# A change to a kernel

A Trainium2 kernel in raw Bass. Each change is traced through the code before it is run; then its result is given, and at the end why.

## The inputs

From the reference program:

~~~python
D_MODEL = 2048
BATCH = 1
SEQ = 256
DEPTH = 1
N_HEADS = 16
QK_NOPE_DIM = 128
QK_ROPE_DIM = 64
QK_HEAD_DIM = QK_NOPE_DIM + QK_ROPE_DIM
V_HEAD_DIM = 128
Q_LORA_RANK = 512
KV_LORA_RANK = 512
ROPE_THETA = 10000.0
Q_BLOCK = 128
POOL_WINDOWS = (2, 4, 8, 16)
POOL_GROUPS = 4
POOL_GROUP_DIM = D_MODEL // 8
POOL_WIDTH = POOL_GROUPS * POOL_GROUP_DIM
N_BRANCHES = 2
D_FF = (8 * D_MODEL + 3 * 256 - 1) // (3 * 256) * 256
EPS = 1e-6
IN_SPLITS = (Q_LORA_RANK, KV_LORA_RANK, QK_ROPE_DIM, POOL_WIDTH, N_BRANCHES * D_MODEL)
D_IN = sum(IN_SPLITS)
CHUNK = 64
SB_HEADS = 8
SB_HEAD_DIM = 128
SB_WIDTH = SB_HEADS * SB_HEAD_DIM
SGU_GROUPS = 8
SGU_GROUP_DIM = 128
SGU_WIDTH = SGU_GROUPS * SGU_GROUP_DIM
SGU_LEN = 128
D_FF_2 = 4 * D_MODEL
IN_COLS = 3 * SB_WIDTH + 2 * SGU_WIDTH + 2 * D_MODEL
_drawn_inputs = setup_inputs
def setup_inputs(seed=0):
    out = dict(first_inputs(seed))
    for name, value in second_inputs(seed + 1).items():
        if name != "x":
            out[name + "_2"] = value
    return out
def setup_inputs(seed=0):
    import zlib
    import numpy as np
    out = dict(_drawn_inputs(seed))
    spreads = {}
    factors = {'attn_norm_g': 4.413,
     'b_gate': 8.0,
     'q_a_norm_g': 8.0,
     'kv_a_norm_g': 8.0,
     'q_norm_g': 8.0,
     'k_norm_g': 8.0,
     'pool_scale': 14.532,
     'ffn_norm_g': 12.816,
     'g_q_2': 200.0,
     'g_k_2': 200.0,
     'sgu_ln_g_2': 38.384,
     'sgu_ln_b_2': 200.0,
     'b_spatial_2': 31.616,
     'g_mix_2': 5.24,
     'g_ff_2': 8.0}
    for name, (base, spread) in spreads.items():
        noise = np.random.default_rng([zlib.crc32(name.encode()), seed]).standard_normal(out[name].shape)
        drawn = base * np.exp(spread * noise) if base else spread * noise
        out[name] = __import__('jax').numpy.asarray(drawn.astype(out[name].dtype))
    for name, factor in factors.items():
        out[name] = (out[name] * factor).astype(out[name].dtype)
    return out
~~~

## The kernel

This version passes the check below. Parts that the changes do not touch are left out, as marked.

~~~python
import numpy as np
import concourse.bass as bass
from concourse import mybir
F32 = mybir.dt.float32
F32R = mybir.dt.float32r
I32 = mybir.dt.int32
ALU = mybir.AluOpType
ACT = mybir.ActivationFunctionType
AX = mybir.AxisListType
P = 128
TOK = 2
S = TOK * P
D = 2048
KC = D // P
N = 512
EPS = 1e-6
Q_RANK, KV_RANK, ROPE, POOL = 512, 512, 64, 1024
# ... lines 18 to 23 left out
COL_KR = COL_KV + KV_RANK
COL_POOL = COL_KR + ROPE
COL_GATE = COL_POOL + POOL
# ... lines 27 to 39 left out
SPLIT = 4
# ... lines 41 to 62 left out
FULL = (KC, N)
# ... lines 64 to 66 left out
KR, KR_END = 2, 3 * KC // 2
PLAN = [
    ("in", 1, [FULL, FULL, (KC, P), FULL, FULL]),
# ... lines 70 to 73 left out
    ("attn_o", 1, [(KC - 4, N)] * 2 + [SHORT] * 2 + [FULL] * 2),
# ... lines 75 to 87 left out
class At:
    def __init__(self, name, i=0):
        gran = panel = 0
        for stage, turns, panels in PLAN:
# ... lines 92 to 94 left out
            gran += turns * sum(sizes)
            panel += turns * len(panels)
        self.i, self.panels = i, panels
        self.gran0, self.panel0 = gran, panel
# ... lines 99 to 101 left out
    def gran(self, p, k=0):
        return self.i * self.per + (self.gran0 + self.starts[p] + k)
    def slot(self, p, k=0):
        return (self.gran0 + self.starts[p] + k) % SPLIT
    def raw_slot(self, p, k=0):
        return (self.gran0 + self.starts[p] + k) // 2 % RAW
    def loads(self, p, k=0):
        gran = self.gran0 + self.starts[p] + k
        return self.i * (16 * self.per // (2 * RAW)) + 16 * (gran // (2 * RAW) + (gran < KR_END))
    def end(self, p):
        return self.gran(p, self.panels[p][0] // 2)
    def panel(self, p):
        return self.i * len(self.panels) + (self.panel0 + p)
    def pair(self, p):
        return (self.panel0 + p) % 2
def two_blocks(nc, x, positions, attn_norm_g, w_in, b_gate, q_a_norm_g, w_q_b, kv_a_norm_g, w_kv_b,
# ... lines 118 to 128 left out
    xres = place("xres", [P, TOK, D])
    lhs_hi = place("lhs_hi", [P, KC, S], F32R)
    lhs_lo = place("lhs_lo", [P, KC, S], F32R)
    raw = place("raw", [P, RAW, 4, N])
    w_hi = place("w_hi", [P, SPLIT, 2, N], F32R)
    w_lo = place("w_lo", [P, SPLIT, 2, N], F32R)
    mix_at = at_byte[0]
    mix = place("mix", [P, TOK, 2 * D])
    tri = place("tri", [P, 2 * P], F32R, mix_at + 4 * (2 * TOK * D - 2 * P))
    act_at = at_byte[0]
    act_t = place("act_t", [P, KC, S])
# ... lines 140 to 150 left out
    gain_t = place("gain_t", [P, KC])
# ... lines 152 to 174 left out
    def part(start, *shape):
        size = int(np.prod(shape))
        ap = arena[:, start:start + size]
        if len(shape) == 2:
            return ap.rearrange("p (a b) -> p a b", a=shape[0])
        if len(shape) == 3:
            return ap.rearrange("p (a b c) -> p a b c", a=shape[0], b=shape[1])
        return ap
    gain = part(0, D)
    pool_x = [part(512, 4, 4 * TOK, 32), part(2560, 4, 4 * TOK, 32)]
    pool_m = [part(1536, 4, 4 * TOK, 32), mix[:, 1, 0:1024].rearrange("p (a n i) -> p a n i", a=4, n=4 * TOK)]
    u_t = mix[:, 0, 0:D].rearrange("p (c s) -> p c s", c=8)
    sums_a = mix[:, 1, 0:D].rearrange("p (c s) -> p c s", c=8)
# ... lines 188 to 194 left out
    v_rows = [xres[:, 0, 1536:2048].rearrange("p (t h d) -> p t h d", t=TOK, h=2), part(1536, TOK, 2, VDIM)]
    p_x = xres[:, 0, 768:1536].rearrange("p (f n i) -> p f n i", f=4, n=6)
# ... lines 197 to 202 left out
    qk_x = xres[:, 0, 0:1536].rearrange("p (f n i) -> p f n i", f=4, n=12)
    qk_m = xres[:, 1, 0:1536].rearrange("p (a n i) -> p a n i", a=4, n=12)
# ... lines 205 to 208 left out
    squares = xres[:, 0, 0:TOK * 2 * QK].rearrange("p (t h d) -> p t h d", t=TOK, h=2)
# ... lines 210 to 216 left out
    gates = part(0, TOK, N)
    first_product = part(1024, N)
    turn_in = part(4096, 4, 4 * TOK, 32)
    turn_out = part(5120, 4, 4 * TOK, 32)
    us_x = part(0, 4, 4 * TOK, 32)
# ... lines 222 to 227 stand in the diff
    HALVED = [r == 3 or kq == 3 for r, f, kq in BLOCKS]
    def pool_moves(n):
        return 16 * sum(8 if HALVED[m] else 16 for m in range(n % 2, n + 1, 2))
    def sp_moves(n):
        return 16 * sum(8 for m in range(n % 2, n + 1, 2) if HALVED[m])
# ... lines 233 to 239 left out
    k_head = mix[:, 1, (SB_HEADS - 1) * N:(SB_HEADS - 1) * N + S]
    v_head = part(1792, TOK, P)
    gain_qk = mix[:, 0, D:2 * D]
    qk_rows = mix[:, 1, D:D + 1024].rearrange("p (a b) -> p a b", a=TOK)
    qk_sq = mix[:, 1, D + 1024:2 * D].rearrange("p (a b) -> p a b", a=TOK)
    ln_g, ln_b = mix[:, 0, 0:SGU], mix[:, 0, SGU:2 * SGU]
    ws_raw = mix[:, 1, 0:1024].rearrange("p (g j) -> p g j", g=GROUPS)
    ws_t = mix[:, 1, 1024:2048].rearrange("p (g i) -> p g i", g=GROUPS)
    kr_raw = act_t[:, 8:16, :].rearrange("p a (b n) -> p (a b) n", n=P)
    w_grp = act_t[:, 8:16, :].rearrange("p (g c) d -> p g c d", g=4)
    gain_rows = act_t[0:KC, 0, 0:P]
    zeros = part(0, P)
    cq_rows = mix[:, :, D:D + N]
    ckv_rows = mix[:, :, D + N:D + 2 * N]
    u_rows = mix[:, :, D + 2 * N:2 * D]
# ... lines 255 to 269 left out
    pairs = [nc.alloc_psum_tensor(f"pair{i}", [P, TOK, N], F32) for i in range(2)]
# ... lines 271 to 274 left out
    sem = nc.alloc_semaphore
# ... lines 276 to 278 left out
    gran_used = sem("gran_used")
    evac_done = sem("evac_done")
    ident_loaded = sem("ident_loaded")
    zeros_ready = sem("zeros_ready")
    x_first = sem("x_first")
# ... lines 284 to 289 stand in the diff
    scaled = sem("scaled")
    loaded = {n: sem("loaded_" + n) for n in (
        "con", "pos", "cols", "cq", "pool", "qk", "bias", "gain", "qk2", "ln", "gain_rows")}
    side_go = sem("side_go")
    bias_used = sem("bias_used")
# ... lines 295 to 298 left out
    lhs_hi_ready = sem("lhs_hi_ready")
# ... lines 300 to 383 left out
    def hid_rows(low, c0):
        return low[:, c0:c0 + 4, :].rearrange("p c (t a i) -> p (c t) a i", t=TOK, a=4)
# ... lines 386 to 403 left out
    with block:
        @block.sync
        def _(sp):
            def load(at, p, w, col, row0=0, groups=None, skipped=0):
                kch, n = at.panels[p]
                for g in range(kch // 4) if groups is None else groups:
                    k = 2 * g
                    sp.wait_ge(lo_ready, at.gran(p, k) + 2 - skipped)
                    rows = w[bass.ds(row0 + g * 4 * P, 4 * P), bass.ds(col, n)]
                    sp.dma_start(raw[:, at.raw_slot(p, k), :, 0:n],
                                 rows.rearrange("(c p) n -> p c n", p=P)
                                 ).then_inc(raw_loaded[at.raw_slot(p, k)], 16)
            def move_half(n):
                sp.wait_ge(row_flipped, n + 1)
                r, f, kq = BLOCKS[n - 2]
                sp.wait_ge(lhs_ready, 8 * f + 2 * kq + 2)
                for f in range(2, 4):
                    for a in range(4):
                        sp.dma_start(turn_t[n % 2][f * 32:(f + 1) * 32, a],
                                     turn_x[n % 2][a * 32:(a + 1) * 32, f]).then_inc(half_moved[n % 2], 16)
            w1, w2 = w_in[0], w_in_2[0]
            at = At("in")
            for b in range(4):
                blk = slice(b * N, (b + 1) * N)
                if b == 0:
                    sp.dma_start(xres[:, 0, blk], x[0, 0:P, blk]).then_inc(x_first, 16)
                    sp.dma_start(xres[:, 1, blk], x[0, P:S, blk]).then_inc(x_loaded[0], 16)
                else:
                    sp.dma_start(xres[:, :, blk], token_rows(x[0])[:, :, blk]).then_inc(x_loaded[b], 16)
                if b < 2:
                    rows = w1[b * 4 * P:(b + 1) * 4 * P, COL_POOL:COL_POOL + N].rearrange("(c p) n -> p c n", p=P)
# ... lines 435 to 442 stand in the diff
            with sp.Fori(0, 2) as i:
                for p in range(2):
                    load(At("pool", i), p, w_pool_o[0], i * (2 * N) + p * N)
            def move_p(u):
                sp.wait_ge(p_flipped, u)
                for f in range(2, 4):
                    for a in range(4):
                        sp.dma_start(p_m[f * 32:(f + 1) * 32, a], p_x[a * 32:(a + 1) * 32, f]
                                     ).then_inc(p_moved_sp, 16)
            def sub(at, p, u, has_values=True):
                load(at, p, w1, u * N + COL_GATE)
# ... lines 454 to 457 left out
            def move_qk(u):
                sp.wait_ge(qk_flipped, u)
                for f in range(2, 4):
                    for a in range(4):
                        sp.dma_start(qk_m[f * 32:(f + 1) * 32, a], qk_x[a * 32:(a + 1) * 32, f]
# ... lines 463 to 466 left out
            with sp.Fori(0, (PAIRS - 4) // 2) as i:
# ... lines 468 to 475 left out
            load(at, 1, w_attn_o[0], N, groups=[0])
            move_p(PAIRS - 1)
            load(at, 1, w_attn_o[0], N, groups=[1, 2])
            for p in range(2):
                load(at, 2 + p, w_attn_o[0], p * N, (KC - 4) * P)
            load(at, 4, w_attn_o[0], 2 * N)
            sp.wait_ge(qk_done, 1)
            sp.wait_ge(av_done, PAIRS - 1)
            sp.dma_start(xres[:, 0, :], x[0, 0:P, :]).then_inc(x_again, 16)
            sp.dma_start(xres[:, 1, 0:1536], x[0, P:S, 0:1536]).then_inc(x_again, 16)
# ... lines 486 to 488 left out
            load(at, 1, w_out[0], N, groups=[0])
            move_half(3)
            load(at, 1, w_out[0], N, groups=[1, 2, 3])
# ... lines 492 to 495 left out
            load(at, 1, w_ffn_up[0], 0, groups=[0])
            move_half(7)
            load(at, 1, w_ffn_up[0], 0, groups=[1, 2, 3])
            def load_unit(at, u, col):
# ... lines 500 to 502 left out
                sp.wait_ge(lo_ready, at.gran(p, k) + 2)
                for w, wide_w, signal in ((0, w_ffn_gate[0], raw_loaded[r]), (1, w_ffn_up[0], up_loaded[r])):
                    rows = wide_w[2 * u * P:(2 * u + 2) * P, bass.ds(col, N)]
                    sp.dma_start(slot[:, :, w, :], rows.rearrange("(c p) n -> p c n", p=P)).then_inc(signal, 16)
# ... lines 507 to 511 left out
            with sp.Fori(0, NB1 - 2) as i:
                ffn_block(At("ffn", i), i)
            ffn_block(At("ffn_last"), NB1 - 2)
            for j in range(4):
                load(At("ffn_last"), 6 + j, w_ffn_down[0], j * N, (NB1 - 1) * N)
                if j == 1:
                    sp.wait_ge(flipped, NB1)
                    sp.wait_ge(moved_taken, NB1 - 1)
                    for f in range(2, 4):
                        for a in range(4):
                            sp.dma_start(turn_out[f * 32:(f + 1) * 32, a],
# ... lines 523 to 525 left out
            load(at, 0, w2, 0, groups=[0])
            for b in range(4):
                load(at, (b + 1) // 4, w2, (b + 1) // 4 * N, groups=[(b + 1) % 4])
                move_half(8 + b)
            load(at, 1, w2, N, groups=[1, 2, 3])
            for p in range(2, 10):
                load(at, p, w2, starts[p // 2] + p % 2 * N)
            with sp.Fori(0, 2) as i:
# ... lines 534 to 539 left out
            with sp.Fori(0, 4) as i:
# ... lines 541 to 544 left out
            load(at, 1, w_out_2[0], N, groups=[0])
            move_half(15)
            load(at, 1, w_out_2[0], N, groups=[1, 2, 3])
# ... lines 548 to 551 left out
            load(at, 1, w_ff1_2[0], N, groups=[0])
            move_half(19)
            load(at, 1, w_ff1_2[0], N, groups=[1, 2, 3])
            def load_wide_unit(at, u, col):
                p, k = unit(u)
                r = at.raw_slot(p, k)
                sp.wait_ge(lo_ready, at.gran(p, k) + 2)
                rows = w_ff1_2[0][2 * u * P:(2 * u + 2) * P, bass.ds(col, 2 * N)]
                sp.dma_start(raw[:, r].rearrange("p (c w) n -> p c (w n)", w=2),
                             rows.rearrange("(c p) n -> p c n", p=P)).then_inc(raw_loaded[r], 16)
# ... lines 562 to 566 left out
            with sp.Fori(0, TURNS2 - 1) as i:
# ... lines 568 to 572 left out
            for j in range(3):
                sp.wait_ge(evac_done, last.panel(6 + j) + 1 + EVAC_CREDIT)
                sp.dma_start(token_rows(out[0])[:, :, j * N:(j + 1) * N],
                             xres[:, :, j * N:(j + 1) * N]).then_inc(out_done, 16)
            for n, (t, c0, c1) in enumerate(TAIL):
                sp.wait_ge(tail_rows, n + 1)
                sp.dma_start(out[0, t * P:(t + 1) * P, c0:c1], xres[:, t, c0:c1]).then_inc(out_done, 16)
            sp.wait_ge(out_done, (3 + len(TAIL)) * 16)
        @block.gpsimd
# ... lines 582 to 587 stand in the diff
            with nc.allow_non_contiguous_dma("a few columns"):
                pool.dma_start(pos_i[:], positions[0].rearrange("(t p) -> p t", p=P)).then_inc(loaded["pos"], 16)
                pool.dma_start(cols[:, 0:8], pool_scale[0].rearrange("g (c p) -> p (g c)", p=P)
                               ).then_inc(loaded["cols"], 16)
                pool.dma_start(cols[:, 8:16], b_spatial_2[0].rearrange("g p -> p g")).then_inc(loaded["cols"], 16)
# ... lines 593 to 602 left out
            pool.wait_ge(lo_ready, At("in").gran(KR, KC // 2 - 1) + 1 + LO_CREDIT)
# ... lines 604 to 611 left out
            nc.gpsimd.memset(mix[:, :, D:2 * D], 1.0).then_inc(mix_ones, 1)
# ... lines 613 to 637 left out
            def move_rows(n):
                pool.wait_ge(row_flipped, n + 1)
                if n >= 2:
                    r, f, kq = BLOCKS[n - 2]
                    pool.wait_ge(lhs_ready, 8 * f + 2 * kq + 2)
# ... lines 643 to 646 left out
            def add_sums(j, b):
# ... lines 648 to 651 left out
                pool.dma_start(xres[:, :, j * N:(j + 1) * N], sums[:, j % 2], accum_op=ALU.add
# ... lines 653 to 695 left out
        def _(act):
            def hi(at, p, k0, k1, after_panel=None):
                for k in range(k0, k1):
                    width = at.panels[p][1] if after_panel is None else after_panel
                    act.wait_ge(raw_loaded[at.raw_slot(p, k)], at.loads(p, k))
                    act.wait_ge(gran_used, at.gran(p, k) + 1)
                    h = (at.gran0 + at.starts[p] + k) % 2
                    nc.scalar.activation(w_hi[:, at.slot(p, k), :, 0:width],
                                         raw[:, at.raw_slot(p, k), 2 * h:2 * h + 2, 0:width],
                                         ACT.Copy).then_inc(hi_ready, 1)
            def panel_done(at, p):
                act.wait_ge(gran_used, at.end(p) + SPLIT)
# ... lines 708 to 710 left out
            def squares_of(b, at=None, p=None):
                if at is not None:
                    act.wait_ge(evac_done, at.panel(p) + 1 + EVAC_CREDIT)
                for t in range(TOK):
                    nc.scalar.activation(mix[:, 1, 2 * D - N:2 * D], xres[:, t, b * N:(b + 1) * N],
# ... lines 716 to 724 left out
            def first_half(b):
                act.wait_ge(raw_first[b], 16)
                act.wait_ge(gran_used, at.gran(0, 2 * b) + 1)
                nc.scalar.activation(w_hi[:, at.slot(0, 2 * b), :, :], raw[:, b, 0:2, :],
                                     ACT.Copy).then_inc(hi_ready, 1)
            def scaled_pieces(kq):
                for p in (2 * kq, 2 * kq + 1):
                    t = p % 2
                    act.wait_ge(scaled, p + 1)
                    nc.scalar.activation(lhs_hi[:, 4 * kq:4 * kq + 4, t * P:(t + 1) * P],
                                         mix[:, t, kq * N:(kq + 1) * N].rearrange("p (c t) -> p c t", c=4),
                                         ACT.Copy).then_inc(lhs_hi_ready, 1)
            def moved_block(n, kq, free):
# ... lines 738 to 740 left out
                act.wait_ge(gran_used, free)
                nc.scalar.activation(hid_rows(lhs_hi, 4 * kq), turn_t[n % 2].rearrange("p a n i -> p n a i"),
                                     ACT.Copy).then_inc(lhs_hi_ready, 2)
            def refill(kq):
                nc.scalar.activation(lhs_hi[:, 4 * kq:4 * kq + 4, :], act_t[:, 4 * kq:4 * kq + 4, :],
                                     ACT.Copy).then_inc(lhs_hi_ready, 1)
            def bridge(r, at, p, nxt, between=None):
                n = 4 * (r - 1)
                for kq in range(2):
                    hi(at, p, 4 + 2 * kq, 6 + 2 * kq)
                    moved_block(n + kq, kq, at.gran(p, 2 * kq + 2) + SPLIT)
                hi(at, p, 8, 12)
                moved_block(n + 2, 2, at.gran(p, 6) + SPLIT)
# ... lines 754 to 756 left out
                moved_block(n + 3, 3, at.gran(p, 8) + SPLIT)
                hi(nxt, 0, 7, 8)
            act.sem_inc(gran_used, SPLIT)
            at = At("in")
            first_half(0)
            scaled_pieces(0)
# ... lines 763 to 781 stand in the diff
            act.drain().then_inc(sines, 1)
            act.wait_ge(x_inv_ready, 1)
            def low_squares(p):
                panel_done(at, p)
                for t in range(TOK):
                    nc.scalar.activation(junk, pairs[at.pair(p)][:, t, :], ACT.Square,
# ... lines 788 to 790 left out
            def hi_kr(k0, k1):
                act.wait_ge(kr_loaded, 16)
                for k in range(k0, k1):
                    act.wait_ge(gran_used, at.gran(KR, k) + 1)
# ... lines 795 to 797 left out
            for p in range(3, 5):
# ... lines 799 to 802 left out
                if p == 3:
                    panel_done(at, 2)
# ... lines 805 to 874 left out
            def attend_e(u):
                act.wait_ge(av_done, u)
                nc.scalar.activation(act_t[:, 2 * u - 2:2 * u, :] if isinstance(u, int) else act_t[:, bass.ds(u * 2 - 2, 2), :],
                                     aux[:, 0, :].rearrange("p (h t) -> p h t", h=2), ACT.Copy
                                     ).then_inc(av_stored, 1)
            def rows_q(at, p, u):
                panel_done(at, p)
                nc.scalar.activation(squares, pairs[at.pair(p)][:, :, 0:2 * QK].rearrange(
                    "p t (h d) -> p t h d", h=2), ACT.Square).then_inc(q_sq, 1)
            def rows_kv(at, p, u, odd):
                panel_done(at, p)
# ... lines 886 to 889 left out
            def sub(at, p, u, has_last, odd, has_values, last=False):
# ... lines 891 to 901 left out
                if last:
                    panel_done(at, p)
# ... lines 904 to 950 left out
            def hid_turn(b, c0=0, first=0, split=False, dst=low_hi):
# ... lines 952 to 956 left out
                nc.scalar.activation(hid_rows(dst, c0), turn_out.rearrange("p a n i -> p n a i"),
                                     ACT.Copy).then_inc(hid_hi_ready, 1)
            def gate_function(at, p, b, func, src):
                panel_done(at, p)
# ... lines 961 to 969 left out
            def hi_seven(at, u, i):
# ... lines 971 to 975 left out
                act.wait_ge(gran_used, at.gran(p, k) + 2)
# ... lines 977 to 1127 left out
            def head2(at, p, head, last=False):
# ... lines 1129 to 1143 left out
                if last:
                    for kq in range(2):
                        act.wait_ge(gran_used, at.gran(p, 2 * kq + 2) + SPLIT)
# ... lines 1147 to 1150 left out
                if last:
                    act.wait_ge(gran_used, at.gran(p, 6) + SPLIT)
# ... lines 1153 to 1155 left out
                for t in range(TOK):
                    nc.scalar.activation(mix[:, t, bass.ds(head * N, N)], pairs[at.pair(p)][:, t, :],
# ... lines 1158 to 1160 left out
                nc.scalar.activation(act_t[:, bass.ds(head + 8, 1), :].rearrange("p a t -> p (a t)"),
# ... lines 1162 to 1244 left out
        def _(dve):
            v = nc.vector
            def lo(at, p, k0, k1, width=None):
                for k in range(k0, k1):
                    n = at.panels[p][1] if width is None else width
                    h = (at.gran0 + at.starts[p] + k) % 2
                    dve.wait_ge(hi_ready, at.gran(p, k) + 1)
                    v.tensor_tensor(w_lo[:, at.slot(p, k), :, 0:n],
                                    raw[:, at.raw_slot(p, k), 2 * h:2 * h + 2, 0:n],
                                    w_hi[:, at.slot(p, k), :, 0:n].bitcast(F32),
                                    ALU.subtract).then_inc(lo_ready, 1)
            def panel_done(at, p):
                dve.wait_ge(gran_used, at.end(p) + SPLIT)
# ... lines 1258 to 1270 left out
            def gained(b):
                c = slice(b * N, (b + 1) * N)
                v.tensor_tensor(mix[:, :, c], xres[:, :, c],
                                gain[:, c].unsqueeze(1).broadcast_to([P, TOK, N]), ALU.mult)
                dve.drain()
            def refill(n_hi, kq):
                dve.wait_ge(lhs_hi_ready, n_hi + kq + 1)
                c = slice(4 * kq, 4 * kq + 4)
                v.tensor_tensor(lhs_lo[:, c, :], act_t[:, c, :], lhs_hi[:, c, :].bitcast(F32),
                                ALU.subtract).then_inc(lhs_ready, 2)
            def flip_rows(n):
# ... lines 1282 to 1285 left out
                kq = BLOCKS[n][2]
                v.transpose(turn_x[n % 2].rearrange("p f n i -> p n f i"),
                            mix[:, :, kq * N:(kq + 1) * N].rearrange("p t (c d) -> p c t d", c=4)
                            ).then_inc(row_flipped, 1)
            def moved_block(n_hi, n, kq):
                dve.wait_ge(lhs_hi_ready, n_hi + 2 * kq + 2)
                v.tensor_tensor(hid_rows(lhs_lo, 4 * kq), turn_t[n % 2].rearrange("p a n i -> p n a i"),
                                hid_rows(lhs_hi, 4 * kq).bitcast(F32), ALU.subtract).then_inc(lhs_ready, 2)
# ... lines 1294 to 1307 left out
            def rope(dst, src, tmp_a, tmp_b, heads):
                def table(t):
                    return t if heads is None else t.unsqueeze(2).broadcast_to([P, TOK, heads, ROPE])
# ... lines 1311 to 1352 left out
            v.memset(k_rope[ROPE:P, 0, :], 0.0)
            v.memset(k_rope[0:ROPE, 1, :], 0.0)
            dve.sem_inc(lo_ready, LO_CREDIT)
            dve.sem_inc(evac_done, EVAC_CREDIT)
            at = At("in")
# ... lines 1358 to 1365 stand in the diff
                                    gain_t[:, 4 * b:4 * b + 4].unsqueeze(2).broadcast_to([P, 4, P]),
                                    ALU.mult).then_inc(scaled, 1)
                for p in (2 * b, 2 * b + 1):
                    t = p % 2
                    dve.wait_ge(lhs_hi_ready, p + 1)
                    v.tensor_tensor(lhs_lo[:, 4 * b:4 * b + 4, t * P:(t + 1) * P],
                                    mix[:, t, b * N:(b + 1) * N].rearrange("p (c t) -> p c t", c=4),
                                    lhs_hi[:, 4 * b:4 * b + 4, t * P:(t + 1) * P].bitcast(F32),
# ... lines 1374 to 1384 stand in the diff
                inverse_root(n_roots, cq_inv, cq_ss, Q_RANK)
                v.tensor_tensor(cq_inv, cq_inv, x_inv, ALU.mult)
                dve.drain()
                for t in range(TOK):
                    ins = v.scalar_tensor_tensor(rows[:, t, :], pairs[at.pair(p)][:, t, :],
# ... lines 1390 to 1399 left out
            def pooled(g, sums, c):
                w = POOL_WINDOWS[g]
                out_t, own = act_t[:, 2 * g:2 * g + 2, :], u_t[:, 2 * g:2 * g + 2, :]
# ... lines 1403 to 1405 left out
                v.tensor_tensor(out_t[:, :, 0:w], part_sums, per_count[:, 0:w].unsqueeze(1).broadcast_to([P, 2, w]),
# ... lines 1407 to 1433 left out
            def lo_kr(k0, k1):
                for k in range(k0, k1):
                    dve.wait_ge(hi_ready, at.gran(KR, k) + 1)
# ... lines 1437 to 1446 left out
            for p in range(1, 5):
                if p == 4:
                    rope_key()
                    sums_first(at)
                elif p == 2:
# ... lines 1452 to 1458 stand in the diff
                                        x_inv[:, t:t + 1], None, ALU.mult)
                        if p == 2:
                            lo_kr(4 + 2 * t, 6 + 2 * t)
                    dve.drain().then_inc(evac_done, 1)
                if p == 2:
                    flip_u(1)
                    rope_tables()
                if p == 4:
                    dve.wait_ge(loaded["cq"], 32)
                    low_norm(3, 1, 1, gain_cq, cq_rows)
# ... lines 1469 to 1475 stand in the diff
            nxt = At("pool")
            lo(nxt, 0, 0, 4)
            for j in range(8):
                dve.wait_ge(low_hi_ready, j // 2 * 2 + 2)
                v.scalar_tensor_tensor(low_lo[:, j, :], aux[:, j // 2, (j % 2) * S:(j % 2 + 1) * S],
                                       cols[:, j:j + 1], low_hi[:, j, :].bitcast(F32),
                                       ALU.mult, ALU.subtract).then_inc(low_ready, 1)
            panel_done(at, 4)
            low_norm(4, 2, 2, gain_ckv, ckv_rows)
            for b, rows in enumerate((cq_rows, ckv_rows)):
                v.transpose(low_x[b].rearrange("p f n i -> p n f i"),
                            rows.rearrange("p t (c d) -> p c t d", c=4)).then_inc(low_flipped, 1)
            with dve.Fori(0, 2) as i:
                at = At("pool", i)
                for p in range(2):
                    lo(at, p, 4, 8)
                    panel_done(at, p)
                    v.tensor_copy(mix[:, :, bass.ds(i * (2 * N) + p * N, N)], pairs[at.pair(p)][:]
# ... lines 1494 to 1500 left out
            def per_head(scales, first, n):
                return scales[:, first:first + 4].rearrange("p (t h) -> p t h", t=TOK).unsqueeze(3).broadcast_to(
                    [P, TOK, 2, n])
            def attend_a(u, between=None):
                v.tensor_tensor(ss[:, 4:8].rearrange("p (t h) -> p t h", t=TOK),
                                ss[:, 4:8].rearrange("p (t h) -> p t h", t=TOK),
                                kr_ss.unsqueeze(2).broadcast_to([P, TOK, 2]), ALU.add)
# ... lines 1508 to 1513 left out
                v.tensor_tensor(k_rope_rows, krr[:].unsqueeze(2).broadcast_to([P, TOK, 2, ROPE]),
                                per_head(inv, 4, ROPE), ALU.mult)
                dve.drain()
            def attend_b(u, has_values=False):
# ... lines 1518 to 1524 left out
                for n, rows in ((0, q_rows), (4, k_rows)):
                    v.transpose(qk_x[:, :, n:n + 4, :].rearrange("p f n i -> p n f i"),
                                rows[:, :, :, 0:NOPE].rearrange("p t h d -> p h t d"))
                for n, rows in ((8, q_rope_rows), (10, k_rope_rows)):
                    v.transpose(qk_x[:, :, n:n + 2, :].rearrange("p f n i -> p n f i"),
                                rows.rearrange("p t h d -> p t (h d)"))
                dve.drain().then_inc(qk_flipped, 1)
            def attend_c(u, between=None):
# ... lines 1533 to 1548 left out
                v.tensor_tensor(probs[:, :, 0:P], probs[:, :, 0:P],
                                row_inv[:, 0:2].unsqueeze(2).broadcast_to([P, 2, P]), ALU.mult)
                v.tensor_tensor(probs[:, :, P:3 * P], probs[:, :, P:3 * P],
                                row_inv[:, 2:4].unsqueeze(2).broadcast_to([P, 2, 2 * P]), ALU.mult)
# ... lines 1553 to 1556 left out
            def sub(at, p, u, has_last, has_values, last=False):
# ... lines 1558 to 1570 left out
                panel_done(at, p)
# ... lines 1572 to 1586 left out
                v.tensor_tensor(q_rows, qp, gain_q.unsqueeze(1).unsqueeze(1).broadcast_to([P, TOK, 2, QK]),
# ... lines 1588 to 1593 left out
                m = mix[:, :, bass.ds(u * N, N)]
# ... lines 1595 to 1600 left out
                v.tensor_tensor(k_rows[:, :, :, 0:NOPE], kp,
                                gain_k[:, 0:NOPE].unsqueeze(1).unsqueeze(1).broadcast_to([P, TOK, 2, NOPE]),
# ... lines 1603 to 1615 left out
            def add_branch(pair, col):
                a = mix[:, :, bass.ds(col + D, N)]
                m = mix[:, :, bass.ds(col, N)]
# ... lines 1619 to 1622 left out
            def add_x(at, p, col, pair=None):
                panel_done(at, p)
                xs = xres[:, :, col:col + N]
                ps = pairs[at.pair(p) if pair is None else pair][:]
                v.tensor_tensor(xs, xs, ps, ALU.add)
# ... lines 1628 to 1639 left out
            panel_done(at, 2)
# ... lines 1641 to 1643 left out
            panel_done(at, 3)
# ... lines 1645 to 1647 left out
            panel_done(at, 4)
            add_branch(at.pair(4), 2 * N)
            flip_rows(2)
            def last_branch():
                panel_done(at, 5)
# ... lines 1653 to 1672 left out
            def hid_turn(b, c0=0, dst=(low_hi, low_lo)):
                dve.wait_ge(hid_hi_ready, b + 1)
                v.tensor_tensor(hid_rows(dst[1], c0), turn_out.rearrange("p a n i -> p n a i"),
                                hid_rows(dst[0], c0).bitcast(F32), ALU.subtract).then_inc(moved_taken, 1)
# ... lines 1677 to 1700 left out
            def lo_blocks(at, u):
                p, k = unit(u)
                dve.wait_ge(hi_ready, at.gran(p, k) + 2)
# ... lines 1704 to 1854 left out
            def qk_norm(p):
# ... lines 1856 to 1864 left out
                rows = qk_rows.rearrange("p t (h d) -> p t h d", h=4)
# ... lines 1866 to 1900 left out
            v.tensor_tensor(vs, vs, ln_g.unsqueeze(1).broadcast_to([P, TOK, SGU]), ALU.mult)
# ... lines 1902 to 1904 left out
            v.tensor_tensor(vs, vs, ln_b.unsqueeze(1).broadcast_to([P, TOK, SGU]), ALU.add)
# ... lines 1906 to 1964 left out
            def mix_turn(at, i):
                m = mix[:, :, bass.ds(i * N, N)]
                panel_done(at, 0)
# ... lines 1968 to 1974 left out
            panel_done(at, 1)
            add_branch(at.pair(1), 0)
            flip_rows(12)
            for i in range(1, 3):
# ... lines 1979 to 1982 left out
                panel_done(at, 1)
# ... lines 1984 to 1986 left out
            def last_mix():
                panel_done(at, 1)
# ... lines 1989 to 2087 left out
                lo(at, 7 + j, 0, 4)
                add_x(at, 6 + j, j * N)
            for n, (t, c0, c1) in enumerate(TAIL):
                dve.wait_ge(tail_mm, n + 1)
                v.tensor_tensor(xres[:, t, c0:c1], xres[:, t, c0:c1], tail_bank[n][:, 0:c1 - c0], ALU.add)
# ... lines 2093 to 2099 stand in the diff
                parts = [(c, t, c0 + 2 * k + c, slice(t * P, (t + 1) * P)) for c in range(2) for t in range(TOK)]
# ... lines 2101 to 2107 stand in the diff
                    nc.tensor.matmul(ps[:, t, 0:n], lo_t[:, ch, tok], w_hi[:, s, c, 0:n], start=False, stop=False)
# ... lines 2109 to 2115 stand in the diff
            def gemm(at, p, left, c0=0, groups=None, ps=None, start=True, stop=True, free=None):
                ps = pairs[at.pair(p)] if ps is None else ps
                kch = at.panels[p][0]
                groups = range(kch // 4) if groups is None else groups
                if free is not None:
                    pe.wait_ge(*free)
                elif groups[0] == 0:
                    bank_free(at, p)
                for g in groups:
                    granule(at, p, 2 * g, left, c0, ps, start, stop)
                    granule(at, p, 2 * g + 1, left, c0, ps, start, stop)
            wide, low = (lhs_hi, lhs_lo), (low_hi, low_lo)
            def turn(dst, src):
                return nc.tensor.transpose(dst, src, ident[0:src.shape[0], :])
            def gemm_after(at, f, n_hi):
                bank_free(at, 0)
                for g in range(4):
                    pe.wait_ge(lhs_hi_ready, n_hi + 2 * g + 2)
                    granule(at, 0, 2 * g, wide, 0, pairs[at.pair(0)], low_part=8 * f + 2 * g + 2)
                    granule(at, 0, 2 * g + 1, wide, 0, pairs[at.pair(0)])
            def x_pieces(kq):
                for p in (2 * kq, 2 * kq + 1):
                    if p == 0:
                        pe.wait_ge(x_first, 16)
                    else:
                        pe.wait_ge(x_loaded[kq], 16)
                    if p == 3:
                        pe.wait_ge(gain_t_ready, 1)
                    if p >= 4:
                        pe.wait_ge(scaled, p - 3)
                    for c in range(4):
                        ins = turn(aux[:, p % 4, c * P:(c + 1) * P],
                                   xres[:, p % 2, (4 * kq + c) * P:(4 * kq + c + 1) * P])
                    ins.then_inc(turned, 1)
# ... lines 2150 to 2156 left out
            nc.tensor.transpose(aux[:, 3, 0:KC], gain_rows, ident[0:KC, 0:KC]).then_inc(gain_turned, 1)
            at = At("in")
            def first_granule(k):
                s = at.slot(0, k)
                ps = pairs[at.pair(0)]
                parts = [(c, t, 2 * k + c, slice(t * P, (t + 1) * P)) for t in range(TOK) for c in range(2)]
                pe.wait_ge(hi_ready, at.gran(0, k) + 1)
                for c, t, ch, tok in parts:
                    if c == 0:
                        pe.wait_ge(lhs_hi_ready, k // 2 * 2 + t + 1)
                    nc.tensor.matmul(ps[:, t, :], lhs_hi[:, ch, tok], w_hi[:, s, c, :], start=ch == 0, stop=False)
                for c, t, ch, tok in parts:
                    if c == 0:
                        pe.wait_ge(lhs_ready, k // 2 * 2 + t + 1)
                    nc.tensor.matmul(ps[:, t, :], lhs_lo[:, ch, tok], w_hi[:, s, c, :], start=False, stop=False)
                pe.wait_ge(lo_ready, at.gran(0, k) + 1 + LO_CREDIT)
                for c, t, ch, tok in parts:
                    mm = nc.tensor.matmul(ps[:, t, :], lhs_hi[:, ch, tok], w_lo[:, s, c, :], start=False,
                                          stop=ch == KC - 1)
                mm.then_inc(gran_used, 1)
# ... lines 2177 to 2187 stand in the diff
                pe.wait_ge(lo_ready, at.gran(2, k) + 1 + LO_CREDIT)
                s = at.slot(2, k)
                for c in range(2):
                    ch = 2 * k + c
                    nc.tensor.matmul(dst, w_hi[:, s, c, 0:P], lhs_hi[:, ch, :], start=ch == 0, stop=False)
                    nc.tensor.matmul(dst, w_lo[:, s, c, 0:P], lhs_hi[:, ch, :], start=False, stop=False)
                    mm = nc.tensor.matmul(dst, w_hi[:, s, c, 0:P], lhs_lo[:, ch, :], start=False,
                                          stop=ch == KC - 1)
                mm.then_inc(gran_used, 1)
            gemm(at, 3, wide, groups=[0, 1])
# ... lines 2198 to 2202 left out
            gemm(at, 3, wide, groups=[2, 3])
            gemm(at, 4, wide)
            pe.wait_ge(loaded["pool"], 16)
            pe.wait_ge(pool_out, 1)
            for j in range(8):
                dst = aux[:, j // 2, (j % 2) * S:(j % 2 + 1) * S]
                g, d = j // 2, j % 2
                for c in range(2):
                    mm = nc.tensor.matmul(dst, w_grp[:, g, c, d * P:(d + 1) * P], act_t[:, 2 * g + c, :],
# ... lines 2212 to 2214 left out
            with pe.Fori(0, 2) as i:
                for p in range(2):
                    for g in range(2):
                        pe.wait_ge(low_ready, 4 * g + 4)
                        gemm(At("pool", i), p, low, groups=[g])
# ... lines 2220 to 2274 left out
            def sub(at, p, u, has_last, odd, has_values):
                gemm(at, p, wide, groups=[0, 1])
                if has_values:
                    values(u - 1, odd)
                gemm(at, p, wide, groups=[2, 3])
# ... lines 2280 to 2283 left out
                gemm(at, p + 1, low)
                gemm(at, p + 2, low, 4)
# ... lines 2286 to 2294 left out
            gemm(at, 0, wide, groups=[0], stop=False)
            pe.wait_ge(lhs_ready, 12)
            gemm(at, 0, wide, groups=[1], stop=False)
            values(PAIRS - 1, 0)
            pe.wait_ge(lhs_ready, 14)
            granule(at, 0, 4, wide, 0, pairs[at.pair(0)], stop=False)
            turn_qk()
            granule(at, 0, 5, wide, 0, pairs[at.pair(0)], stop=False)
            score(PAIRS, True)
            bank_free(at, 1)
            granule(at, 1, 0, wide, 0, pairs[at.pair(1)], stop=False)
            granule(at, 1, 1, wide, 0, pairs[at.pair(1)], stop=False)
            granule(at, 1, 2, wide, 0, pairs[at.pair(1)], stop=False)
            turn_p()
            granule(at, 1, 3, wide, 0, pairs[at.pair(1)], stop=False)
            last_values()
            granule(at, 1, 4, wide, 0, pairs[at.pair(1)], stop=False)
            granule(at, 1, 5, wide, 0, pairs[at.pair(1)], stop=False)
            pe.wait_ge(lhs_ready, 16)
            for p in range(2):
                gemm(at, 2 + p, wide, KC - 4, start=False)
            gemm(at, 4, wide)
            gemm(at, 5, wide)
            at = At("out")
            gemm_after(at, 2, 12)
            for p in range(1, 4):
                gemm(at, p, wide)
# ... lines 2322 to 2324 left out
            gemm(at, 1, wide)
            def ordinary(at, u, five=False):
# ... lines 2327 to 2329 left out
                for c in range(2):
# ... lines 2331 to 2333 left out
                    pe.wait_ge(hi_ready, at.gran(p, k) + 1)
# ... lines 2335 to 2339 left out
                    pe.wait_ge(lo_ready, at.gran(p, k) + 1 + LO_CREDIT)
# ... lines 2341 to 2343 left out
                    mm.then_inc(gran_used, 1)
            def seven(at, u, i, five=False):
# ... lines 2346 to 2366 left out
                pe.wait_ge(hi_ready, at.gran(p, k) + 2)
                pe.wait_ge(lo_ready, at.gran(p, k) + 2 + LO_CREDIT)
# ... lines 2369 to 2376 left out
                product(aux[:, 3, :], form(S4), block_of(B21), five).then_inc(gran_used, 2)
                if five and u == 0:
                    bank_free(at, 1)
# ... lines 2380 to 2499 left out
            for n, (t, c0, c1) in enumerate(TAIL):
                tok, cs = slice(t * P, (t + 1) * P), slice(c0 - 3 * N, c1 - 3 * N)
                for ch in range(8):
                    s, c = at.slot(9, ch // 2), ch % 2
                    if n == 0 and c == 0:
                        pe.wait_ge(hi_ready, at.gran(9, ch // 2) + 1)
                        pe.wait_ge(lo_ready, at.gran(9, ch // 2) + 1 + LO_CREDIT)
                    ps = tail_bank[n][:, 0:c1 - c0]
# ... lines 2508 to 2543 left out
~~~

## The check

Each version is built for the chip and then run in the instruction-level simulator with its race detector on. The run must end, and the outputs must be finite and agree with the reference within bounds. A version can fail by a data race, a semaphore race, a deadlock, NaN or inf, wrong values, a read of memory that it has not written, or a refusal by the build. The simulator fills memory that was never written with NaN and refuses most reads of bytes that still belong to an earlier tile. The race detector takes semaphore waits and drains, with what follows from them, as order. Queue order serves between TensorE's matmuls and transposes, except in the row-tile case below; on another engine it does not order a compute instruction's write after an earlier compute instruction's read, whatever the distance. It also counts as data races, when nothing orders them, two engines on one PSUM bank and 32-partition quadrant, reads included; two matmuls from different row tiles of one tiling mode into one bank and quadrant; and two Pool instructions in which different Q7 cores both read or both write the same 16 partitions, the cores being counted from each operand's start partition. A wait on an engine's compute instruction covers its earlier compute instructions. Most reads of SBUF or PSUM bytes last written under another tensor's name are refused, padding included.

## Change 1, to the kernel above

~~~diff
--- before.py
+++ after.py
@@ -222,6 +222,8 @@
     us_t = part(1024, 4, 4 * TOK, 32)
     low_x = [part(0, 4, 4 * TOK, 32), part(2048, 4, 4 * TOK, 32)]
     low_t = [part(1024, 4, 4 * TOK, 32), part(3072, 4, 4 * TOK, 32)]
+    x_flip = [part(512, 4, 4 * TOK, 32), part(2560, 4, 4 * TOK, 32)]
+    x_turn = [part(1536, 4, 4 * TOK, 32), act_t[:, 1:5, :].rearrange("p a (n i) -> p a n i", i=32)]
     turn_x = [turn_in, part(2048, 4, 4 * TOK, 32)]
     turn_t = [turn_out, part(3072, 4, 4 * TOK, 32)]
     BLOCKS = [(r, f, kq) for r, f in ((1, 2), (2, 3), (3, 4), (4, 6), (5, 7)) for kq in range(4)]
@@ -284,6 +286,9 @@
     kr_loaded = sem("kr_loaded")
     raw_first = [sem(f"raw_first{r}") for r in range(2)]
     x_loaded = [sem(f"x_loaded{b}") for b in range(4)]
+    x_flipped = sem("x_flipped")
+    x_moved_pool = [sem(f"x_moved_pool{j}") for j in range(2)]
+    x_moved_sp = [sem(f"x_moved_sp{j}") for j in range(2)]
     x_inv_ready = sem("x_inv_ready")
     gain_turned = sem("gain_turned")
     gain_t_ready = sem("gain_t_ready")
@@ -435,8 +440,17 @@
                     sp.dma_start(raw[:, b, 0:2, :], rows[:, 0:2]).then_inc(raw_first[b], 16)
                     sp.dma_start(raw[:, b, 2:4, :], rows[:, 2:4]).then_inc(raw_loaded[b], 16)
                 else:
-                    load(at, 0, w1, COL_POOL, groups=[b])
-            load(at, 1, w1, COL_POOL + N)
+                    load(at, 0, w1, COL_POOL + N, -2 * 4 * P, groups=[b])
+            def move_x(j):
+                sp.wait_ge(x_flipped, j + 1)
+                for f in range(2, 4):
+                    for a in range(4):
+                        sp.dma_start(x_turn[j][f * 32:(f + 1) * 32, a],
+                                     x_flip[j][a * 32:(a + 1) * 32, f]).then_inc(x_moved_sp[j], 16)
+            load(at, 0, w1, COL_POOL, -2 * 4 * P, groups=[4, 5])
+            move_x(0)
+            move_x(1)
+            load(at, 1, w1, COL_POOL + N, groups=[2, 3])
             sp.dma_start(kr_raw, w1[:, COL_KR:COL_KR + P].rearrange("(c p) n -> p c n", p=P)).then_inc(kr_loaded, 16)
             load(at, 3, w1, 0, skipped=KC // 2)
             load(at, 4, w1, COL_KV)
@@ -582,6 +596,12 @@
         def _(pool):
             def to_all(dst, row, what):
                 pool.dma_start(dst, row.partition_broadcast(P)).then_inc(loaded[what], 16)
+            for j in range(2):
+                pool.wait_ge(x_flipped, j + 1)
+                for f in range(2):
+                    for a in range(4):
+                        pool.dma_start(x_turn[j][f * 32:(f + 1) * 32, a], x_flip[j][a * 32:(a + 1) * 32, f]
+                                       ).then_inc(x_moved_pool[j], 16)
             pool.wait_ge(x_loaded[3], 16)
             pool.wait_ge(ident_loaded, 16)
             pool.dma_start(con[:, P:C_END], consts[:, P:C_END]).then_inc(loaded["con"], 16)
@@ -763,19 +783,25 @@
             hi(at, 0, 1, 2)
             first_half(1)
             scaled_pieces(1)
-            hi(at, 0, 3, 5)
-            scaled_pieces(2)
-            hi(at, 0, 5, 7)
-            scaled_pieces(3)
-            hi(at, 0, 7, 8)
-            for b in range(4):
-                hi(at, 1, b, b + 1)
+            def squares_loaded(b):
                 act.wait_ge(x_loaded[b], 16)
                 if b == 0:
                     act.wait_ge(x_first, 16)
                 squares_of(b)
+            hi(at, 0, 3, 6)
+            squares_loaded(0)
+            hi(at, 0, 6, 7)
+            squares_loaded(1)
+            hi(at, 0, 7, 9)
+            scaled_pieces(2)
+            hi(at, 0, 9, 11)
+            scaled_pieces(3)
+            hi(at, 0, 11, 12)
+            for b in range(2, 4):
+                hi(at, 0, 10 + b, 11 + b)
+                squares_loaded(b)
             x_norm(0)
-            hi(at, 1, 4, 8)
+            hi(at, 1, 6, 8)
             act.wait_ge(angles, 1)
             nc.scalar.activation(cosd[:, :, 0:HALF], cosd[:, :, HALF:ROPE], ACT.Sin)
             nc.scalar.activation(sind[:, :, HALF:ROPE], sind[:, :, 0:HALF], ACT.Sin)
@@ -1358,8 +1384,24 @@
             dve.wait_ge(gain_turned, 1)
             v.tensor_copy(gain_t[:], aux[:, 3, 0:KC])
             dve.drain().then_inc(gain_t_ready, 1)
+            def flip_x(j):
+                dve.wait_ge(x_loaded[2 + j], 16)
+                v.transpose(x_flip[j].rearrange("p f n i -> p n f i"),
+                            xres[:, :, (2 + j) * N:(3 + j) * N].rearrange("p t (c d) -> p c t d", c=4)
+                            ).then_inc(x_flipped, 1)
+            def scale_moved(b):
+                dve.wait_ge(x_moved_pool[b - 2], 128)
+                dve.wait_ge(x_moved_sp[b - 2], 128)
+                rows = x_turn[b - 2].rearrange("p a (c t) i -> p c t a i", t=TOK)
+                for t in range(TOK):
+                    v.tensor_tensor(mix[:, t, b * N:(b + 1) * N].rearrange("p (c a i) -> p c a i", c=4, a=4),
+                                    rows[:, :, t],
+                                    gain_t[:, 4 * b:4 * b + 4].unsqueeze(2).unsqueeze(3).broadcast_to([P, 4, 4, 32]),
+                                    ALU.mult).then_inc(scaled, 1)
             for b in range(4):
-                for p in (2 * b, 2 * b + 1):
+                if b >= 2:
+                    scale_moved(b)
+                for p in (2 * b, 2 * b + 1) if b < 2 else ():
                     dve.wait_ge(turned, p + 1)
                     v.tensor_tensor(mix[:, p % 2, b * N:(b + 1) * N].rearrange("p (c t) -> p c t", c=4),
                                     aux[:, p % 4, :].rearrange("p (c t) -> p c t", c=4),
@@ -1374,11 +1416,15 @@
                                     ALU.subtract).then_inc(lhs_ready, 1)
                 if b == 0:
                     lo(at, 0, 0, 3)
-                elif b < 3:
-                    lo(at, 0, 2 * b + 1, 2 * b + 3)
+                elif b == 1:
+                    lo(at, 0, 3, 5)
+                    flip_x(0)
+                    lo(at, 0, 5, 6)
+                    flip_x(1)
+                    lo(at, 0, 6, 8)
                 else:
-                    lo(at, 0, 7, 8)
-            lo(at, 1, 0, 4)
+                    lo(at, 0, 2 * b + 4, 2 * b + 6)
+            lo(at, 0, 12, 14)
             x_norm(0, 0)
             def low_norm(p, n_sums, n_roots, gains, rows):
                 dve.wait_ge(sumsq, n_sums + 1)
@@ -1452,7 +1498,10 @@
                     lo_kr(0, 4)
                 elif p > 1:
                     lo(at, p, 0, 4)
-                panel_done(at, p - 1)
+                if p == 1:
+                    dve.wait_ge(gran_used, at.gran(0, 12) + SPLIT)
+                else:
+                    panel_done(at, p - 1)
                 if p <= 2:
                     for t in range(TOK):
                         v.tensor_scalar(u_rows[:, t, (p - 1) * N:p * N], pairs[at.pair(p - 1)][:, t, :],
@@ -1469,7 +1518,7 @@
                 if p == 4:
                     sums_last(at)
                 elif p != 2:
-                    lo(at, p, 4, 8)
+                    lo(at, p, 6 if p == 1 else 4, 8)
                 if p == 1:
                     rope_angles()
                     flip_u(0)
@@ -2093,7 +2142,7 @@
                 dve.drain().then_inc(tail_rows, 1)
         @block.tensor
         def _(pe):
-            def granule(at, p, k, left, c0, ps, start=True, stop=True, low_part=None):
+            def granule(at, p, k, left, c0, ps, start=True, stop=True, low_part=None, begin=False, end=None):
                 kch, n = at.panels[p]
                 hi_t, lo_t = left
                 s = at.slot(p, k)
@@ -2101,7 +2150,7 @@
                 pe.wait_ge(hi_ready, at.gran(p, k) + 1)
                 for c, t, ch, tok in parts:
                     nc.tensor.matmul(ps[:, t, 0:n], hi_t[:, ch, tok], w_hi[:, s, c, 0:n],
-                                     start=start and k == 0 and c == 0, stop=False)
+                                     start=(begin or start and k == 0) and c == 0, stop=False)
                 if low_part is not None:
                     pe.wait_ge(lhs_ready, low_part)
                 for c, t, ch, tok in parts:
@@ -2109,7 +2158,7 @@
                 pe.wait_ge(lo_ready, at.gran(p, k) + 1 + LO_CREDIT)
                 for c, t, ch, tok in parts:
                     mm = nc.tensor.matmul(ps[:, t, 0:n], hi_t[:, ch, tok], w_lo[:, s, c, 0:n], start=False,
-                                          stop=stop and 2 * k + c == kch - 1)
+                                          stop=stop and 2 * k + c == (end or kch) - 1)
                 mm.then_inc(gran_used, 1)
             def bank_free(at, p):
                 pe.wait_ge(evac_done, at.panel(p) - 1 + EVAC_CREDIT)
@@ -2177,11 +2226,18 @@
             x_pieces(0)
             warm(8)
             bank_free(at, 0)
-            for k in range(KC // 2):
+            for k in range(4):
                 first_granule(k)
-                if k in (0, 2, 4):
-                    x_pieces(k // 2 + 1)
-            gemm(at, 1, wide)
+                if k == 0:
+                    x_pieces(1)
+            bank_free(at, 1)
+            for k in range(4, 8):
+                granule(at, 0, k, wide, -8, pairs[at.pair(1)], False, False, begin=k == 4)
+            for kq in range(2, 4):
+                pe.wait_ge(lhs_hi_ready, 2 * kq + 2)
+                granule(at, 0, 2 * kq + 4, wide, -8, pairs[at.pair(0)], False, False, low_part=2 * kq + 2)
+                granule(at, 0, 2 * kq + 5, wide, -8, pairs[at.pair(0)], False, True, end=24)
+            gemm(at, 1, wide, groups=[2, 3])
             bank_free(at, 2)
             dst = pairs[at.pair(2)][:, 0, 0:S]
             for k in range(KC // 2):
~~~

### Trace

1. Hunks in order.
 - Views: `x_flip` at arena elements 512..1535 and 2560..3583; `x_turn[0]` at 1536..2559, `x_turn[1]` over `act_t` chunks 1..4.
 - Semaphores: `x_flipped`, `x_moved_pool[2]`, `x_moved_sp[2]`.
 - SP: new weight load order, plus `move_x`.
 - Pool: 16 moves at the head of its queue.
 - ACT: new order of `hi`, `scaled_pieces` and squares.
 - DVE: `flip_x`, `scale_moved`, new `lo` ranges; panel loop waits at granule 12 for p=1 and runs `lo(at, 1, 6, 8)`.
 - PE: `granule` gains `begin` and `end`; panels 0 and 1 are interleaved; `x_pieces(2)` and `x_pieces(3)` go.

2. Weight rows. `raw_slot` divides by 2 and the skipped panel of 8 granules is one turn of the slots, so RAW is 4 and LO_CREDIT is 8. b=2 loads group 2 from row -1024+1024=0 of `COL_POOL + N`, granules 4,5. b=3 loads row 512, granules 6,7. Groups 4,5 of `COL_POOL` start at rows 1024 and 1536, granules 8..11. `load(at, 1, ..., groups=[2, 3])` starts at rows 1024 and 1536, granules 12..15. No row is negative. Granule 8 waits for `lo_ready` 10, two real ones, which frees slot 0. `loads(0, 8)` is 16*(1+1)=32: slot 0 received 16 from the second half of the first load and 16 here. The counts agree.

3. PE chunks. `first_granule` 0..3 use chunks 0..7 in pair 0. Granules 4..7 with c0=-8 use chunks 0..7 in pair 1; `begin=k == 4` starts both t banks at c=0 only. Each t is its own 2 KiB bank, so a start clears only its own group, as the Trainium skill's PSUM page describes the zero region. Granules 8,9 use chunks 8..11 in pair 0, and 10,11 use 12..15, with no start. The stop falls at 2k+c=23, k=11. `gemm(at, 1, wide, groups=[2, 3])` uses chunks 8..15 in pair 1; start needs k==0 and stays false; stop is at 15. Weights match: granules 4..7 and 12..15 hold the second column block.

4. Is the left operand ready? Granule 3 has waited for `lhs_hi_ready` 4 and `lhs_ready` 4, which cover chunks 0..7 of both tokens for granules 4..7. kq=2 waits for 6 and 6, kq=3 for 8 and 8. Each `scaled_pieces` adds two and the DVE remainder loop adds two. The later gemm rests on these. Closed.

5. Transpose values. `flip_x` leaves partition a*32+d', index f, n=(c t), i=token in the 32-block. The moves put `x_flip[a*32.., f]` at `x_turn[f*32.., a]`, so the partition becomes f*32+d', the feature, and a the token block. `scale_moved` views n as (c t), takes t, and writes `mix` at c*128+a*32+i, the token. `gain_t[:, 4b+c]` is broadcast over a and i. Shapes are [P,4,4,32] on all three operands, three free dimensions, all SBUF from partition 0. Values equal the removed PE path. `x_turn[1]` is 4*256=1024 elements split as 8*32, as needed.

6. Moves. Pool issues f=0,1 and SP f=2,3, each with four a: 8 DMAs, 128 per j. `scale_moved` waits for 128 on both, the full total, so no partial count of the kind the Trainium skill's DMA page warns of can satisfy it. All four f rows and all a columns are written. `x_flipped` is raised only by DVE, in order.

7. Can the order deadlock?
 - First trip: ACT does granules 0,1,2; DVE runs `lo(0,3)`; PE granule 0 needs `lo` 1, then runs `x_pieces(1)`; DVE scales p=2,3.
 - `hi(3,6)` needs real gran_used 0, 1 and 2. PE granules 0 and 1 need only `lo` 2, already done. So `lo(3,5)`, flip 0, `lo(5,6)`, flip 1 proceed.
 - `hi` 6 and 7 need used 3 and 4, and granules 2,3 need `lo` 4. `hi` 8 needs used 5; granule 4 needs `lo` 5. All precede.
 - `scaled_pieces(2)` needs scaled 5,6, which follow `lo(6,8)`; that needs `hi` 7, issued before. Closed.

8. Last trips: `hi(9,11)` needs used 6 and 7, from granules 5 and 6 with `lo` 7. `lo(8,10)` needs `hi` 9. `scaled_pieces(3)` follows `scale_moved(3)`. `hi` 11 needs used 8, `hi` 12 used 9 (granule 8, `lo` 9, lhs 6), `hi` 13 used 10. `hi(at, 1, 6, 8)` is granules 14,15, used 11 and 12; granules 10,11 need `lo` 12, from `lo(10,12)`. DVE then does `lo(12,14)` and later 14,15. Each granule has exactly one `hi` and one `lo`, in order.

9. Do SP and Pool block anyone? SP issues granules 8..11 before `move_x`; granule 10 waits for real `lo` 4, done by `lo(3,5)` before flip 0. After the moves, granule 12 needs `lo` 6, which is free. Pool now holds back constants and column loads until both flips. The printed DVE, ACT and PE work before the flips names none of "con", "pos" or "cols". The issuer of the `gain_rows` load is in a left-out line; nothing printed places it on Pool.

10. Evacuation. p=1 waits for gran_used 12+SPLIT, granules 0..11, all of pair 0; PE writes only pair 1 then, different banks. p=2 uses `panel_done(at, 1)`, 16. `bank_free(at, 1)` needs evac 0 real and `bank_free(at, 2)` needs 1, from p=1. No bank meets two engines.

11. Memory reuse. Do the flips hit live bytes? `zeros` ends at 128. `x_flip[0]`, `x_turn[0]` and `x_flip[1]` are exactly `pool_x[0]`, `pool_m[0]` and `pool_x[1]`, used by the following u flips. DVE rewrites `x_flip` only after the move waits; the moves into `pool_m[0]` follow a DVE flip, which covers the earlier reads of `x_turn[0]`. `gain_rows` is chunk 0 and `kr_raw` chunks 8..15, outside 1..4. `pooled` writes `act_t` on DVE much later, after printed drains such as `dve.drain().then_inc(evac_done, 1)`. Names stay `arena` and `act_t`. Overlays in left-out lines cannot be checked.

12. Removed waits. PE no longer waits for x blocks 2,3; DVE does, through `x_loaded[2 + j]`, and ACT through its own waits. `turned` now ends at 4 and the printed waits go no higher than p+1 with b<2. `scaled` still ends at 8. Squares keep order 0..3, so the sum counts stand.

13. Forecast: the riskiest new access is DVE's read of `x_turn`, closed by the two waits for 128; next is the interleaved accumulation, closed by `begin` and the bank split. No printed line shows a fault. What remains is the unprinted overlays and Pool loads. The change should pass.

Verdict before the run: it passes the check (chance of passing: 84 in 100).

### Result

The version passed the check. It also gave the right result on a Trainium2 chip.

## Why change 1 passed

A near version failed with a semaphore race:

~~~text
SemaphoreRace: DVE (I-5075) waits for semaphore $119 x_moved_pool >= 128, which can be met by Pool (I-1251) (incremented it to 16), Pool (I-1252) (incremented it to 32), Pool (I-1253) (incremented it to 48), Pool (I-1254) (incremented it to 64), Pool (I-1255) (incremented it to 80), Pool (I-1256) (incremented it to 96), Pool (I-1257) (incremented it to 112), Pool (I-1258) (incremented it to 128) and also by Pool (I-1260) (incremented it to 144), Pool (I-1261) (incremented it to 160), Pool (I-1262) (incremented it to 176), Pool (I-1263) (incremented it to 192), Pool (I-1264) (incremented it to 208), Pool (I-1265) (incremented it to 224), Pool (I-1266) (incremented it to 240), Pool (I-1267) (i [cut]
~~~

From that version to this one (the hunks that bear on the fault; 2 others are left out):

~~~diff
--- before.py
+++ after.py
@@ -288,6 +288,6 @@
     x_loaded = [sem(f"x_loaded{b}") for b in range(4)]
     x_flipped = sem("x_flipped")
-    x_moved_pool = sem("x_moved_pool")
-    x_moved_sp = sem("x_moved_sp")
+    x_moved_pool = [sem(f"x_moved_pool{j}") for j in range(2)]
+    x_moved_sp = [sem(f"x_moved_sp{j}") for j in range(2)]
     x_inv_ready = sem("x_inv_ready")
     gain_turned = sem("gain_turned")
@@ -447,5 +447,5 @@
                     for a in range(4):
                         sp.dma_start(x_turn[j][f * 32:(f + 1) * 32, a],
-                                     x_flip[j][a * 32:(a + 1) * 32, f]).then_inc(x_moved_sp, 16)
+                                     x_flip[j][a * 32:(a + 1) * 32, f]).then_inc(x_moved_sp[j], 16)
             load(at, 0, w1, COL_POOL, -2 * 4 * P, groups=[4, 5])
             move_x(0)
@@ -602,5 +602,5 @@
                     for a in range(4):
                         pool.dma_start(x_turn[j][f * 32:(f + 1) * 32, a], x_flip[j][a * 32:(a + 1) * 32, f]
-                                       ).then_inc(x_moved_pool, 16)
+                                       ).then_inc(x_moved_pool[j], 16)
             pool.wait_ge(x_loaded[3], 16)
             pool.wait_ge(ident_loaded, 16)
@@ -1390,6 +1391,6 @@
                             ).then_inc(x_flipped, 1)
             def scale_moved(b):
-                dve.wait_ge(x_moved_pool, 128 * (b - 1))
-                dve.wait_ge(x_moved_sp, 128 * (b - 1))
+                dve.wait_ge(x_moved_pool[b - 2], 128)
+                dve.wait_ge(x_moved_sp[b - 2], 128)
                 rows = x_turn[b - 2].rearrange("p a (c t) i -> p c t a i", t=TOK)
                 for t in range(TOK):
~~~

The easiest place to break is the completion count of the moves. `flip_x(0)` and `flip_x(1)` both come before `scale_moved(2)` on DVE, so both `x_flipped` increments can be out before DVE waits for the first block, and nothing holds j=1 moves back until j=0 moves land. Each j has 2 f times 4 a = 8 DMAs per queue, or 128. The near version used one `x_moved_pool` for both and waited `128 * (b - 1)`, so 128 at b=2. Its message shows exactly that wait, met by I-1251 to I-1258 (16 to 128) and also by I-1260 onward (144 and up), the second batch.

The deciding rule is behind the message: an increment that a wait does not count may not be able to meet it, unless it is ordered after the wait or after the increments that the wait counts. The Trainium skill's DMA page gives the physical reason: DMAs in flight finish per engine, so later ones can fill an earlier count.

Here `.then_inc(x_moved_pool[j], 16)` and `dve.wait_ge(x_moved_pool[b - 2], 128)` give each block its own semaphore whose whole total is 128, and `x_moved_sp[j]` does the same for SP. The shared `x_moved_sp` had the same form; the cut message does not show it. The reordered `hi` calls on ACT do not bear on this race.

The trace in hindsight. The forecast was right. Step 6 decided it: 8 DMAs per queue and block, 128 on each indexed semaphore. It closed partial counts, but did not ask what a count shared by j=0 and j=1 would do, although step 7 placed both flips before the first move wait. Recounted: granule 8 waits for 10, two real after the credit of 8; `hi` 8 waits for 9, five real; granules 0 to 15 each get one `hi` and one `lo`. Step 11 leaned on left-out overlays and step 9 on the unprinted issuer of the `gain_rows` load; the pass settles both for the checker, and the correct chip result adds evidence without proving every overlap ordered.

To carry over. When two batches of DMAs can be in flight before the first is waited for by itself, and nothing orders the second batch's increments after the first's, check that each batch has its own semaphore and that the wait equals that batch's full total; on a shared semaphore a threshold that counts only the first batch does not then identify the batch.
